# A change to a kernel

A Trainium2 kernel in raw Bass. Each change is traced through the code before it is run; then its result is given, and at the end why.

## The inputs

From the reference program:

~~~python
D_MODEL = 1024
BATCH = 1
SEQ = 512
DEPTH = 4
DEC_BATCH = 8
DEC_SEQ = 1
PAST_LEN = 2048
PAGE_SIZE = 128
N_MIXERS = 3
N_NSA = (DEPTH + 2) // 3
N_RWKV = (DEPTH + 1) // 3
N_CONV = DEPTH // 3
HEAD_DIM = 64
N_HEADS = D_MODEL // HEAD_DIM
N_KV_HEADS = 4
GROUP = N_HEADS // N_KV_HEADS
KV_W = N_KV_HEADS * HEAD_DIM
CMP_LEN = 32
CMP_STRIDE = 16
CMP_RATIO = CMP_LEN // CMP_STRIDE
CMP_HIDDEN = 2 * HEAD_DIM
SEL_BLOCK = 64
N_SEL = 16
WINDOW = 512
Q_BLOCK = 32
ROPE_THETA = 10000.0
NSA_IN = N_HEADS * HEAD_DIM + 6 * KV_W + 3 * N_HEADS
RWKV_HEAD = 64
RWKV_HEADS = D_MODEL // RWKV_HEAD
DECAY_LORA = 64
AAA_LORA = 64
GATE_LORA = 128
GN_EPS = RWKV_HEAD * 1e-5
CONV_W = 31
D_FF = -(-8 * D_MODEL // (3 * 256)) * 256
RMS_EPS = 1e-6
LN_EPS = 1e-5
kernel_name = 'hybrid_nsa_rwkv7_conformer_step'
~~~

The reference program's inputs, by name, type and shape:

~~~text
x_prompt: float32 [1, 512, 1024]
x_sample: float32 [8, 1, 1024]
cache_nsa: float32 [2, 160, 128, 4, 4, 64]
cache_nsa_win: float32 [2, 8, 512, 2, 4, 64]
state_rwkv_wkv: float32 [1, 8, 16, 64, 64]
state_rwkv_shift: float32 [1, 8, 1024]
state_conv: float32 [1, 8, 30, 1024]
page_table: int32 [8, 16]
norms: float32 [4, 2, 1024]
ffn_w_gu: float32 [4, 1024, 5632]
ffn_w_down: float32 [4, 2816, 1024]
nsa_w_in: float32 [2, 1024, 2608]
nsa_q_norm: float32 [2, 64]
nsa_k_norm: float32 [2, 3, 64]
nsa_cmp_pe: float32 [2, 2, 32, 64]
nsa_cmp_w1: float32 [2, 2, 32, 64, 128]
nsa_cmp_w2: float32 [2, 2, 128, 64]
nsa_w_out: float32 [2, 1024, 1024]
rwkv_mix: float32 [1, 6, 1024]
rwkv_w_rkv: float32 [1, 3, 1024, 1024]
rwkv_w0: float32 [1, 1024]
rwkv_w1: float32 [1, 1024, 64]
rwkv_w2: float32 [1, 64, 1024]
rwkv_a0: float32 [1, 1024]
rwkv_a1: float32 [1, 1024, 64]
rwkv_a2: float32 [1, 64, 1024]
rwkv_g1: float32 [1, 1024, 128]
rwkv_g2: float32 [1, 128, 1024]
rwkv_k_k: float32 [1, 1024]
rwkv_k_a: float32 [1, 1024]
rwkv_r_k: float32 [1, 16, 64]
rwkv_ln_w: float32 [1, 1024]
rwkv_ln_b: float32 [1, 1024]
rwkv_w_out: float32 [1, 1024, 1024]
conv_w_pw1: float32 [1, 1024, 2048]
conv_b_pw1: float32 [1, 2048]
conv_w_dw: float32 [1, 31, 1024]
conv_b_dw: float32 [1, 1024]
conv_ln_w: float32 [1, 1024]
conv_ln_b: float32 [1, 1024]
conv_w_pw2: float32 [1, 1024, 1024]
conv_b_pw2: float32 [1, 1024]
~~~

## The kernel

This version passes the check below. Parts that the changes do not touch are left out, as marked.

~~~python
from contextlib import ExitStack
import concourse.bass as bass
from concourse import mybir
import numpy as np
F32 = mybir.dt.float32
F32R = mybir.dt.float32r
I32 = mybir.dt.int32
ALU = mybir.AluOpType
ACT = mybir.ActivationFunctionType
AXX = mybir.AxisListType.X
P = 128
D = 1024
KC = D // P
SEQ = 512
NB = 8
T = SEQ + NB
HALF = T // 2
# ... lines 18 to 20 left out
HD = 64
NH = 16
NG = 4
KVW = NG * HD
PROJ = D + 6 * KVW + 3 * NH
PAST = 2048
PAGE = 128
NPAGE = PAST // PAGE
# ... lines 29 to 35 left out
        self.sem = sem
        self.base = 0
    def at(self, n):
        return self.base + n
    def close(self, n):
        self.base += n
class Core:
    def __init__(self, nc, ctx, io):
        self.nc, self.ctx, self.io = nc, ctx, io
        self.signals, self.kept, self.idle = {}, {}, []
        self.uid = 0
    def sig(self, name, pool_dma=False):
        found = self.kept if pool_dma else self.signals
        if name not in found:
            if self.idle and not pool_dma:
                found[name] = self.idle.pop()
            else:
                self.uid += 1
                found[name] = Signal(self.ctx.enter_context(self.nc.semaphore(f"{name}_{self.uid}")))
        return found[name]
# ... lines 56 to 61 left out
    def link(self, ins):
        self.n += 1
        ins.then_inc(self.done.sem, 1)
        self.eng.wait_ge(self.done.sem, self.done.at(self.n))
    def close(self):
        self.done.close(self.n)
def tiles(core, stage):
    nc = core.nc
    def sb(name, shape, dt=F32):
        core.uid += 1
        return stage.enter_context(nc.sbuf_tensor(f"{name}_{core.uid}", shape, dt))
    def ps(name, shape, dt=F32):
        core.uid += 1
        return stage.enter_context(nc.psum_tensor(f"{name}_{core.uid}", shape, dt))
    return sb, ps
# ... lines 77 to 79 left out
        mm = pe.matmul(ps[:, a, 0:HALF], core.ones[:, :], core.ssq[:, a * HALF:(a + 1) * HALF], start=True, stop=True)
# ... lines 81 to 129 left out
class SplitWeights:
    def __init__(self, core, sb, name, kn, width=P, raw=None, used=None, per=1):
# ... lines 132 to 141 left out
    def cut_hi(self, act, kn, n0, j=0, step=0, width=P):
# ... lines 143 to 147 left out
    def cut_lo(self, eng, kn, n0, j=0, step=0, width=P):
# ... lines 149 to 152 left out
    def products(self, pe, out, src_hi, src_lo, k0, kn, first, last, n0, j=0, step=0,
# ... lines 154 to 156 left out
        for a in range(2):
            cols = slice(a * HALF, (a + 1) * HALF)
# ... lines 159 to 166 left out
    def close(self, n):
        for u in range(2):
            self.raw_in[u].close(16 * ((n + 1 - u) // 2))
        for s in (self.hi_ready, self.lo_ready) + ((self.used,) if self.per == 1 else ()):
            s.close(n)
# ... lines 172 to 183 left out
        sb, ps = tiles(core, stage)
# ... lines 185 to 323 left out
def linear_pe(core, pe, slots, src, acc, n, first, K=KC):
# ... lines 325 to 346 left out
def split_linear_pe(core, pe, w, hi, lo, acc, n, n0=0):
# ... lines 348 to 352 left out
def split_linear_dve(core, dve, w, acc, n, n0=0, bias=None):
# ... lines 354 to 370 left out
def conv_stage(core, _):
    nc, io = core.nc, core.io
# ... lines 373 to 385 left out
    with ExitStack() as stage:
        sb, ps = tiles(core, stage)
        sq = sb("sq", [P, KC, T])
# ... lines 389 to 455 left out
        def _(act):
# ... lines 457 to 461 left out
            for c in range(KC):
                w.cut_hi(act, KC, 2 * c + 2)
                act.wait_ge(gsc_ready.sem, gsc_ready.at(c + 1))
                act.activation(gate[c % 2][:, :], gate[c % 2][:, :], ACT.Sigmoid,
                               bias=par[:, B_GATE, c:c + 1]).then_inc(sig_ready.sem, 1)
# ... lines 467 to 593 left out
MIX = ["k_k", "k_a", "r_k", "ln_w", "ln_b", "w0", "a0", "mix0", "mix1", "mix2", "mix3", "mix4", "mix5"]
def rwkv_project(core, stage, r, k, v, s, a, par):
    nc, io = core.nc, core.io
# ... lines 597 to 602 left out
    with ExitStack() as inner:
        sb, ps = tiles(core, inner)
# ... lines 605 to 611 left out
        up = [sb("up_w", [64, D]), sb("up_a", [64, D]), sb("up_g", [P, D])]
        low = [sb("low_w", [64, T]), sb("low_a", [64, T]), sb("low_g", [P, T])]
# ... lines 614 to 658 left out
        def _(act):
# ... lines 660 to 668 left out
            for n in range(3 * KC):
# ... lines 670 to 674 left out
                if m < 2:
                    bias = par[:, MIX.index(("w0", "a0")[m]), c:c + 1]
# ... lines 677 to 714 left out
def rwkv_prepare(core, stage, r, kk, k, v, s, a, wc, par):
    nc, io = core.nc, core.io
    names = ("kk_ready", "kksq_ready", "nsum_ready", "norm_ready", "inv_ready", "bc_ready", "kkn_ready", "cs_ready",
             "dcs_ready", "exp_ready", "exp_used", "rk_ready", "dot_ready", "bonus_ready")
    sg = {n: core.sig("rwkv_" + n) for n in names}
    const_in, stored = core.sig("rwkv_const_in"), core.sig("rwkv_bonus_stored")
    with ExitStack() as inner:
        sb, ps = tiles(core, inner)
# ... lines 723 to 727 left out
        sq = [sb(f"sq{u}", [P, T]) for u in range(2)]
# ... lines 729 to 855 left out
def rwkv_sample(core, stage, r, kk, k, v, s, a):
    nc, io = core.nc, core.io
    tr_ready, tok_ready = core.sig("rws_tr_ready"), core.sig("rws_tok_ready")
    spilled, vec_in, state_in = core.sig("rws_spilled"), core.sig("rws_vec_in"), core.sig("rws_state_in")
# ... lines 860 to 862 left out
    with ExitStack() as inner:
        sb, ps = tiles(core, inner)
        tok = sb("tok", [NB, 6, D])
        vec = sb("vec", [P, 6, HD])
        S = sb("S", [P, HD, HD])
# ... lines 868 to 874 left out
        R, W, K, V, KK, B = range(6)
# ... lines 876 to 944 left out
    nc, io = core.nc, core.io
# ... lines 946 to 949 left out
    sg = {n: core.sig("rwc_" + n) for n in names}
# ... lines 951 to 959 left out
        sb, ps = tiles(core, inner)
# ... lines 961 to 970 left out
        bank = ps("bank", [P, 8, 512])
        A_BANK, U_BANK, X_BANK, Y_BANK = 6, 0, 2, 3
        block = inner.enter_context(nc.Block())
        def at(name, n):
            return sg[name].sem, sg[name].at(n)
# ... lines 976 to 1188 left out
def rwkv_finish(core, stage, y, par):
    nc, io = core.nc, core.io
    names = ("mean_ready", "yc_ready", "sq_ready", "var_ready", "std_ready", "inv_ready", "bc_ready", "n_ready",
             "ln_ready", "bonus_done", "z_full", "z_hi", "z_ready")
    sg = {n: core.sig("rwf_" + n) for n in names}
    in_, bonus_in, lin_used = core.sig("rwf_in"), core.sig("rwf_bonus_in"), core.sig("lin_used")
    with ExitStack() as inner:
        sb, ps = tiles(core, inner)
# ... lines 1197 to 1200 left out
        sq = [sb(f"sq{u}", [P, T]) for u in range(2)]
# ... lines 1202 to 1305 left out
def rwkv_stage(core, _):
    with ExitStack() as stage:
        sb, _ps = tiles(core, stage)
# ... lines 1309 to 1321 left out
HG = NH // NG
CMP_LP = 16
SEG = 16
NSEG_P = SEQ // SEG
NC_P = NSEG_P - 1
NSEG_S = PAST // SEG
NC_S = NSEG_S - 1
NSLC = PAST // HD + 1
NSEL = 16
Q_COL, KV_COL, GATE_COL = 0, D, D + 6 * KVW
NWT = 4
NK = NPAGE + NWT
PGC = 2 * NG * 8 * 8
# ... lines 1335 to 1337 left out
    nc, io = core.nc, core.io
# ... lines 1339 to 1348 left out
        sb, ps = tiles(core, inner)
# ... lines 1350 to 1356 left out
        bank = ps("bank", [P, 8, 512])
# ... lines 1358 to 1467 left out
def nsa_heads(core, j, proj, qnT, qrT, kT, qblk, oT):
    nc, io = core.nc, core.io
    names = ("gain", "sq", "ss", "rt", "kd", "rope", "inv", "krope", "tr", "tr_done")
    sg = {n: core.sig("nsh_" + n) for n in names}
    in_, stored = core.sig("nsh_in"), core.sig("nsh_stored")
    NTT = NT + 1
    with ExitStack() as inner:
        sb, ps = tiles(core, inner)
        cos, sin = sb("cos", [P, NTT, HD]), sb("sin", [P, NTT, HD])
        gq, gk = sb("gq", [P, HD]), sb("gk", [P, 2, HD])
        sq = [core.hT[:].rearrange("p k t -> p (k t)")[:, 24 * HD * u:24 * HD * (u + 1)].rearrange("p (h d) -> p h d", d=HD)
              for u in range(2)]
        ss = [sb(f"ss{u}", [P, 24]) for u in range(2)]
# ... lines 1481 to 1485 left out
        bank = ps("bank", [P, 8, 512])
# ... lines 1487 to 1520 left out
        def _(pe):
# ... lines 1522 to 1540 left out
            for i in range(2):
                for c in range(8):
                    gp, n = c // HG, c % HG
# ... lines 1544 to 1554 left out
        def _(act):
            def squares(t):
                n = rows_of(t)
                if t >= 2:
                    act.wait_ge(sg["ss"].sem, sg["ss"].at(t - 1))
                act.activation(sq[t % 2][0:n, 0:NH], q_of(t), ACT.Square)
                act.activation(sq[t % 2][0:n, NH:24].rearrange("p (a g) d -> p a g d", a=2), k_of(t), ACT.Square
                               ).then_inc(sg["sq"].sem, 1)
            squares(0)
            for t in range(NTT):
# ... lines 1565 to 1567 left out
                act.wait_ge(sg["ss"].sem, sg["ss"].at(t + 1))
                act.activation(ss[t % 2][0:n, :], ss[t % 2][0:n, :], ACT.Sqrt, bias=core.col("eps_rms")[0:n],
                               scale=1.0 / HD).then_inc(sg["rt"].sem, 1)
# ... lines 1571 to 1582 left out
        half = HD // 2
        @block.gpsimd
        def _(pool):
            chain = Chain(core, pool, "pool_chain")
            for i in range(2):
                pool.memset(qblk[i][:], 0.0).then_inc(sg["gain"].sem, 1)
# ... lines 1589 to 1618 left out
        def _(dve):
# ... lines 1620 to 1623 left out
            def sums(t):
                n = rows_of(t)
                dve.wait_ge(sg["sq"].sem, sg["sq"].at(t + 1))
                dve.tensor_reduce(ss[t % 2][0:n, :], sq[t % 2][0:n], AXX, ALU.add).then_inc(sg["ss"].sem, 1)
            sums(0)
            for t in range(NTT):
# ... lines 1630 to 1636 left out
                dve.wait_ge(sg["rt"].sem, sg["rt"].at(t + 1))
# ... lines 1638 to 1658 left out
def nsa_compress_prompt(core, j, w1, w2, pe_emb, bias, g0, kcT, vc):
    nc, io = core.nc, core.io
    names = ("b", "b_done", "tr", "tr_done", "h", "h_done", "o", "v_done", "sq", "ss", "rt", "kn", "t", "t_done")
    sg = {n: core.sig("ncp_" + n) for n in names}
    in_ = core.sig("ncp_in")
    with ExitStack() as inner:
        sb, ps = tiles(core, inner)
# ... lines 1666 to 1668 left out
        hid = sb("hid", [P, 2, NG, NC_P])
        kn, sq = sb("kn", [NC_P, NG, HD]), sb("sq", [NC_P, NG, HD])
        kd = core.hT[:].rearrange("p k t -> p (k t)")[0:NC_P, 2048:2048 + 2 * KVW].rearrange(
            "p (g e d) -> p g e d", g=NG, e=2)
        ss = sb("ss", [NC_P, NG])
        bank = ps("bank", [P, 8, 512])
        block = inner.enter_context(nc.Block())
        def at(n, c):
            return sg[n].sem, sg[n].at(c)
# ... lines 1678 to 1683 left out
        def _(pe):
# ... lines 1685 to 1690 left out
            for n in range(64):
                s, g, lp = n // 32, n // 8 % NG, n % 8
# ... lines 1693 to 1698 left out
            for s in range(2):
                for i in range(CMP_LP):
                    r, lp = i // 8, i % 8
# ... lines 1702 to 1704 left out
            pe.wait_ge(*at("h_done", 2))
# ... lines 1706 to 1710 left out
            pe.wait_ge(*at("kn", 1))
# ... lines 1712 to 1717 left out
        def _(act):
            act.wait_ge(*at("b", 1))
            act.activation(bias[:, :], bank[:, 4, 0:2], ACT.Copy).then_inc(sg["b_done"].sem, 1)
            for i in range(4):
                act.wait_ge(*at("tr", i + 1))
                act.activation(segT[:, i // 2, 2 * (i % 2):2 * (i % 2) + 2].rearrange("p g l n -> p (g l n)"),
                               bank[:, i, :], ACT.Copy).then_inc(sg["tr_done"].sem, 1)
            act.wait_ge(*at("b_done", 1))
            for s in range(2):
                act.wait_ge(*at("h", s + 1))
                act.activation(hid[:, s].rearrange("p g n -> p (g n)"), bank[:, 5 + s, 0:NG * NC_P], ACT.Silu,
                               bias=bias[:, s:s + 1]).then_inc(sg["h_done"].sem, 1)
            act.wait_ge(*at("o", 1))
            act.activation(vc[:], bank[0:NC_P, 7, 256:512].rearrange("p (g d) -> p g d", d=HD), ACT.Copy
                           ).then_inc(sg["v_done"].sem, 1)
            act.activation(sq[:], bank[0:NC_P, 7, 0:256].rearrange("p (g d) -> p g d", d=HD), ACT.Square
                           ).then_inc(sg["sq"].sem, 1)
            act.wait_ge(*at("ss", 1))
            act.activation(ss[:], ss[:], ACT.Sqrt, bias=core.col("eps_rms")[0:NC_P], scale=1.0 / HD
                           ).then_inc(sg["rt"].sem, 1)
            act.wait_ge(*at("t", 1))
            act.activation(kcT[:].rearrange("p g n -> p (g n)"), bank[:, 0, 0:NG * NC_P], ACT.Copy
                           ).then_inc(sg["t_done"].sem, 1)
        @block.vector
        def _(dve):
            chain = Chain(core, dve, "dve_chain")
            dve.wait_ge(*at("sq", 1))
            dve.tensor_reduce(ss[:], sq[:], AXX, ALU.add).then_inc(sg["ss"].sem, 1)
            dve.wait_ge(*at("rt", 1))
# ... lines 1747 to 1752 left out
            ins.then_inc(sg["kn"].sem, 1)
# ... lines 1754 to 1762 left out
    nc, io = core.nc, core.io
    names = ("s", "smax", "exp")
    sg = {n: core.sig("nac_" + n) for n in names}
    in_ = core.sig("nac_in")
    with ExitStack() as inner:
        sb, ps = tiles(core, inner)
        madd, mone = sb("madd", [P, NT, NC_P]), sb("mone", [P, NT, NC_P])
        mx, den = [sb(f"mx{u}", [P, 2, HP]) for u in range(2)], [sb(f"den{u}", [P, 2, HP]) for u in range(2)]
        bank = ps("bank", [P, 8, 512])
        block = inner.enter_context(nc.Block())
        def at(n, c):
            return sg[n].sem, sg[n].at(c)
# ... lines 1775 to 1826 left out
        sg[n].close(NT)
    core.end_stage()
def nsa_attend_causal(core, proj, qrT, kT, pc, vc, oT):
# ... lines 1830 to 1836 stand in the diff
    jobs, first_job, last_job = [], [], []
    for u, (t, g, br) in enumerate(units):
        first_job.append(len(jobs))
# ... lines 1840 to 1855 left out
    with ExitStack() as inner:
        sb, ps = tiles(core, inner)
# ... lines 1858 to 1862 left out
        nm = sb("nm", [P, NS])
# ... lines 1864 to 1869 left out
        def at(n, c):
            return sg[n].sem, sg[n].at(c)
# ... lines 1872 to 1875 left out
            if b < 0:
                return bt[0:NC_P, n % 2, :], pcT[u // 2 % 2][0:NC_P, :]
            return bt[:, n % 2, :], prT[n % NPT][:, :]
# ... lines 1879 to 1884 stand in the diff
                t, g, br = units[i // 4]
                e, c = i % 2, 2 * g + i % 4 // 2
                if i >= NS:
                    pe.wait_ge(*at("exp", i - NS + 1))
                d = slice(64 * e, 64 * e + 64)
                pe.matmul(bs[:, i % NS, 0:P * (t + 1)], qrT[d, c, P * t:P * t + P], kT[d, br * NG + g, 0:P * (t + 1)],
                          start=True, stop=True).then_inc(sg["s"].sem, 1)
            def turn(n):
# ... lines 1893 to 1898 left out
                for hh in range(HG):
                    cols = slice(P * (hh % 2 * 2 + hh // 2), P * (hh % 2 * 2 + hh // 2) + P)
# ... lines 1901 to 1930 left out
        def _(act):
            for i, n in order():
                if n is None:
# ... lines 1934 to 1940 left out
                    act.activation(pr[u % NPR][:, hh, 0:P * (t + 1)], bs[:, i % NS, 0:P * (t + 1)], ACT.Exp,
                                   bias=nm[:, i % NS:i % NS + 1], accum_out=den[u % 2][:, hh:hh + 1]
                                   ).then_inc(sg["exp"].sem, 1)
                elif n % 2:
# ... lines 1945 to 1953 left out
                    act.activation(dst, src, ACT.Copy).then_inc(sg["pa"].sem, 1)
        @block.gpsimd
        def _(pool):
# ... lines 1957 to 1960 left out
            for u in range(NU):
# ... lines 1962 to 1964 left out
                pool.tensor_tensor(x, x, coef[u % 2][:, :].rearrange("p (h o) -> p h o", o=1)
                                   .broadcast_to([P, HG, P * (t + 1)]), ALU.mult).then_inc(sg["scaled"].sem, 1)
# ... lines 1967 to 2014 left out
            chain.close()
    in_.close(16)
    total = {"s": 4 * NU, "mask": 4 * NU, "max": 4 * NU, "exp": 4 * NU, "coef": NU, "scaled": NU, "tr": NJ,
# ... lines 2018 to 2023 stand in the diff
        self.pt = sb("pt", [1, NB * NPAGE], I32)
        self.c2s, self.grp = sb("c2s", [NC_S, NSLC]), sb("grp", [P, P])
        self.keep, self.force = sb("keep", [P, NSLC]), sb("force", [P, NSLC])
        self.own = sb("own", [P, NB])
        self.q, self.gate = sb("q", [P, HD]), sb("gate", [P, 3])
def page_loader(pt, src, dst, landed, b, first, end, step=4):
    def load(eng):
        with eng.Fori(first // step, end // step) as p:
            for i in range(step):
                page = eng.value_load(pt[0:1, bass.ds(p * step + i + NPAGE * b, 1)], min_val=0, max_val=src.shape[0] - 1)
# ... lines 2034 to 2042 stand in the diff
    pg_in = [core.sig(f"nss_pg_in{u}") for u in range(2)]
# ... lines 2044 to 2050 stand in the diff
        kcT = sb("kcT", [P, 2, NC_S])
        bh = [ps(f"bh{u}", [P, 512]) for u in range(2)]
        bs, bo, btc = ps("bs", [P, NPAGE // 4, 512]), ps("bo", [P, 512]), ps("btc", [P, 512])
        bt, bc = btc[:, 0:2 * NC_S], btc[:, 2 * NC_S:2 * NC_S + NH]
# ... lines 2055 to 2060 stand in the diff
        def _(sync):
            sync.dma_start(pt[:], io["page_table"]).then_inc(pt_in.sem, 16)
            sync.wait_ge(pt_in.sem, pt_in.at(16))
            for b in range(NB):
                if b >= 2:
# ... lines 2066 to 2072 stand in the diff
            new = io["s_new"].rearrange("(s g) b d -> s (g b) d", g=NG)
            for i in range(4):
                for n in range(HG):
                    pool.dma_start((new_k, new_v)[i % 2][n::HG, i // 2, :], new[i]).then_inc(new_in.sem, 16)
            pool.dma_start(local.q[:], io["s_q"].rearrange("g b (n d) -> (g b n) d", d=HD)).then_inc(new_in.sem, 16)
            pool.dma_start(local.gate[:], io["s_g3"].rearrange("g b (n j) -> (g b n) j", j=3)).then_inc(new_in.sem, 16)
# ... lines 2079 to 2081 left out
            pool.wait_ge(new_in.sem, new_in.at(16 * (4 * HG + 7)))
        @block.tensor
        def _(pe):
            def compress(b):
                pe.wait_ge(*at("h_done", 4 * b + 4))
                if b:
                    pe.wait_ge(*at("v_done", b))
                    pe.wait_ge(*at("kn", b))
# ... lines 2090 to 2094 left out
            def turn(b):
                pe.wait_ge(*at("kn", b + 1))
                if b:
                    pe.wait_ge(*at("t_done", b))
                for gp in range(2):
                    mm = pe.transpose(bt[:, gp * NC_S:(gp + 1) * NC_S], kn[:, 2 * gp:2 * gp + 2, :],
                                      core.ident[0:NC_S, 0:NC_S])
                mm.then_inc(sg["t"].sem, 1)
            def score(b):
                pe.wait_ge(*at("t_done", b + 1))
                if b:
                    pe.wait_ge(*at("c_done", b))
# ... lines 2107 to 2112 stand in the diff
                for q in range(4):
                    s, gp = q // 2, q % 2
# ... lines 2115 to 2130 stand in the diff
                    for g in range(NG):
                        mm = pe.matmul(bs[32 * g:32 * g + 32, q, :].rearrange("p (k n) -> p k n", k=4), qz[:, g, b, :],
                                       pages[u][:, 4 * q:4 * q + 4, PGC + g // 2 * P:PGC + (g // 2 + 1) * P],
                                       start=(b == 0), stop=(b == NB - 1))
                mm.then_inc(sg["sc"].sem, 1)
            for step in (compress, turn, score):
                step(NB - 1)
        @block.scalar
        def _(act):
            def compress(b):
                act.wait_ge(*at("o", b + 1))
                if b:
                    act.wait_ge(*at("ss", b))
                act.activation(sq[:], bo[0:NC_S, 0:256].rearrange("p (g d) -> p g d", d=HD), ACT.Square
                               ).then_inc(sg["sq"].sem, 1)
                act.activation(vcs[:, b, :], bo[0:NC_S, 256:512], ACT.Copy).then_inc(sg["v_done"].sem, 1)
                act.wait_ge(*at("ss", b + 1))
                act.activation(ss[:], ss[:], ACT.Sqrt, bias=core.col("eps_rms")[0:NC_S], scale=1.0 / HD
                               ).then_inc(sg["rt"].sem, 1)
            def turn(b):
                act.wait_ge(*at("t", b + 1))
                act.activation(kcT[:], bt[:, 0:2 * NC_S].rearrange("p (g c) -> p g c", g=2), ACT.Copy
                               ).then_inc(sg["t_done"].sem, 1)
            def score(b):
                act.wait_ge(*at("c", b + 1))
                act.activation(Sc[:, :].rearrange("p (g b n) -> p g b n", g=NG, b=NB)[:, :, b, :],
# ... lines 2157 to 2162 stand in the diff
                    n = 4 * b + q
# ... lines 2164 to 2174 stand in the diff
                step(NB - 1)
        @block.vector
        def _(dve):
            chain = Chain(core, dve, "dve_chain")
            dve.memset(qz[:], 0.0).then_inc(sg["qz"].sem, 1)
            dve.wait_ge(*at("qz", 1))
            for g in range(NG):
                d = slice(64 * (g % 2), 64 * (g % 2) + 64)
# ... lines 2183 to 2189 stand in the diff
                chain.link(dve.reciprocal(ss[:], ss[:]))
                if b:
                    dve.wait_ge(*at("t", b))
                chain.link(dve.tensor_tensor(kn[:], bo[0:NC_S, 0:256].rearrange("p (g d) -> p g d", d=HD),
                                             ss[:].rearrange("p (g o) -> p g o", o=1).broadcast_to([NC_S, NG, HD]),
# ... lines 2195 to 2207 stand in the diff
    names = ("scT", "nmx", "ecmp", "p", "pT", "pT_done", "blk", "blk_done", "grp", "win", "nm", "masked", "exp", "e",
# ... lines 2209 to 2221 stand in the diff
        wV.append(wkf[:, NK * P + NPAGE * KVW:NK * P + NK * KVW].rearrange("p (k n) -> p k n", n=KVW))
        pc, pT = sb("pc", [P, NC_S]), sb("pT", [NC_S, 2, P])
        small = sb("small", [P, 20])
        den = sb("den", [P, 5])
# ... lines 2226 to 2232 stand in the diff
        fin, fin2 = sb("fin", [P, HD]), sb("fin2", [P, 2, HD])
        probT = wkf[:, 0:NK * P].rearrange("p (k n) -> p k n", n=P)
        bank = ps("bank", [P, 8, 512])
        block = inner.enter_context(nc.Block())
        NMX, DEN_C, R_C, SN, M, EN, DEN, RD, NM, WN = (slice(0, 1), slice(1, 2), slice(2, 3), slice(3, 5), slice(5, 7),
                                                       slice(7, 9), slice(9, 11), slice(11, 13), slice(13, 15), slice(15, 17))
# ... lines 2239 to 2241 left out
        def at(n, c=1):
            return sg[n].sem, sg[n].at(c)
        def y_of(b, window):
            return (2 * (b // 2) + window) * HD
        def load_values(eng, b, first, end):
# ... lines 2247 to 2264 stand in the diff
            act.activation(pc[:, :], bank[:, 0, 0:NC_S], ACT.Exp, bias=small[:, NMX], accum_out=small[:, DEN_C]
                           ).then_inc(sg["ecmp"].sem, 1)
            for i in range(2):
                act.wait_ge(*at("pT", i + 1))
                act.activation(pT[:, i, :], bank[0:NC_S, 1, i * P:(i + 1) * P], ACT.Copy).then_inc(sg["pT_done"].sem, 1)
                if i == 0:
                    act.wait_ge(*at("blk"))
                    act.activation(blk[:, :], bank[:, 2, 0:NSLC], ACT.Copy).then_inc(sg["blk_done"].sem, 1)
            act.wait_ge(*at("nm"))
            for i in range(4):
                act.wait_ge(*at("masked", i + 1))
                act.activation(past[:, QP * i:QP * (i + 1)], past[:, QP * i:QP * (i + 1)], ACT.Exp, bias=small[:, 13:14],
                               accum_out=den[:, i:i + 1]).then_inc(sg["exp"].sem, 1)
            act.activation(win, win, ACT.Exp, bias=small[:, 14:15], accum_out=den[:, 4:5]).then_inc(sg["exp"].sem, 1)
            act.activation(small[:, EN], small[:, EN], ACT.Exp).then_inc(sg["e"].sem, 1)
            for i in range(0, NK // 4, 2):
# ... lines 2281 to 2287 stand in the diff
            act.wait_ge(*at("turned"))
            act.activation(o[:, :], bank[:, 3, 0:P], ACT.Copy).then_inc(sg["o_done"].sem, 1)
        @block.tensor
        def _(pe):
            pe.transpose(bank[:, 0, 0:NC_S], Sc[:, :], core.ident[0:NC_S, 0:NC_S]).then_inc(sg["scT"].sem, 1)
            pe.wait_ge(*at("p"))
            pe.transpose(bank[0:NC_S, 1, 0:P], pc[:, :], core.ident[:, :]).then_inc(sg["pT"].sem, 1)
            pe.wait_ge(*at("pT_done"))
            pe.matmul(bank[:, 2, 0:NSLC], pT[:, 0, :], local.c2s[:, :], start=True, stop=True).then_inc(sg["blk"].sem, 1)
            pe.wait_ge(*at("blk_done"))
            pe.matmul(bank[:, 2, 64:64 + NSLC], local.grp[:, :], blk[:, :], start=True, stop=True).then_inc(sg["grp"].sem, 1)
            pe.wait_ge(*at("p", 2))
            pe.transpose(bank[0:NC_S, 1, P:2 * P], pc[:, :], core.ident[:, :]).then_inc(sg["pT"].sem, 1)
# ... lines 2301 to 2322 left out
            for b in range(NB):
# ... lines 2324 to 2326 left out
                pe.wait_ge(v_in[u].sem, v_in[u].at(16 * (NPAGE + 1) * (b // NVS + 1)))
# ... lines 2328 to 2339 left out
        def _(dve):
# ... lines 2341 to 2346 left out
            dve.tensor_reduce(small[:, NMX], bank[:, 0, 0:NC_S], AXX, ALU.max, negate=True).then_inc(sg["nmx"].sem, 1)
# ... lines 2348 to 2374 left out
            dve.tensor_tensor(small[:, EN], small[:, SN], small[:, M], ALU.subtract).then_inc(sg["nm"].sem, 1)
            for i in range(4):
                part, n = blocks[:, 8 * i:8 * i + 8, :], [P, 8, HD]
# ... lines 2378 to 2409 left out
                ins = dve.scalar_tensor_tensor(out=fin2[:, e, :], in0=y[1], scalar=rd[:, 1, NB - 1:NB], in1=fin[:, :],
                                               op0=ALU.mult, op1=ALU.add)
            ins.then_inc(sg["out"].sem, 1)
# ... lines 2413 to 2418 stand in the diff
        sg[n].close({"p": 2, "pT": 2, "pT_done": 2, "masked": 4, "exp": 5, "wT": 5, "wT_act": 3, "wT_dve": 2, "pv": NB,
                     "taken": NB - 1}.get(n, 1))
    core.end_stage()
def nsa_out(core, j, oT, o):
    nc, io = core.nc, core.io
    hi_done, lo_done = core.sig("nso_hi"), core.sig("nso_lo")
    lin_used = core.sig("lin_used")
    with ExitStack() as inner:
        sb, ps = tiles(core, inner)
        o_hi, o_lo = sb("o_hi", [P, KC, T], F32R), sb("o_lo", [P, KC, T], F32R)
        w = SplitWeights(core, sb, "nso_w", KC)
        sq = [sb(f"sq{u}", [P, T]) for u in range(2)]
# ... lines 2431 to 2443 left out
        def _(act):
            for c in range(KC):
                act.activation(o_hi[:, c, 0:SEQ], oT[:, c, :], ACT.Copy).then_inc(hi_done.sem, 1)
# ... lines 2447 to 2475 left out
        s.close(KC + 2)
    core.end_stage()
def nsa_stage(core, layer):
# ... lines 2479 to 2484 stand in the diff
        bias, g0 = sb("cmp_bias", [P, 2]), sb("cmp_gain", [P, HD])
        qblk = [sb(f"qblk{i}", [P, 2, NB, 8]) for i in range(2)]
        with ExitStack() as prompt:
            sbp, _ps = tiles(core, prompt)
# ... lines 2489 to 2495 left out
            with ExitStack() as early:
                sbe, _ps = tiles(core, early)
                qnT, kcT = sbe("qnT", [P, HP, SEQ]), sbe("kcT", [P, NG, NC_P])
                nsa_heads(core, j, proj, qnT, qrT, kT, qblk, oT)
                nsa_compress_prompt(core, j, w1, w2, pe_emb, bias, g0, kcT, vc)
                nsa_attend_compressed(core, proj, qnT, kcT, pc)
            nsa_attend_causal(core, proj, qrT, kT, pc, vc, oT)
        Sc, vcs = sb("Sc", [NC_S, P]), sb("vcs", [NC_S, NB, KVW])
        prob = sb("prob", [P, NK * P])
# ... lines 2505 to 2514 stand in the diff
def begin_stage(core):
    nc, io = core.nc, core.io
# ... lines 2517 to 2522 stand in the diff
    core.gains = sb("gains", [P, 2 * DEPTH, KC])
    core.ones = sb("ones", [P, P])
    core.ident = sb("ident", [P, P])
    core.cols = sb("cols", [P, len(CONST_COLS)])
    core.col = lambda name: core.cols[:, CONST_COLS.index(name):CONST_COLS.index(name) + 1]
    loaded, squared, added = (core.sig("begin_" + n) for n in ("loaded", "squared", "added"))
    x_in = [core.sig(f"begin_x_in{i}") for i in range(4)]
    with ExitStack() as stage:
        block = stage.enter_context(nc.Block())
        @block.sync
        def _(sync):
            for i in range(4):
                sync.dma_start(core.xT[:, 2 * i:2 * i + 2], io["xT"][:, 2 * i:2 * i + 2]).then_inc(x_in[i].sem, 16)
# ... lines 2536 to 2538 left out
            sync.dma_start(core.cols[:], io["c_cols"]).then_inc(loaded.sem, 16)
            sync.wait_ge(loaded.sem, loaded.at(64))
        @block.scalar
        def _(act):
            for k in range(KC):
                if k % 2 == 0:
                    act.wait_ge(x_in[k // 2].sem, x_in[k // 2].at(16))
                act.activation(core.hT[:, k, :], core.xT[:, k, :], ACT.Square).then_inc(squared.sem, 1)
        @block.vector
        def _(dve):
            for k in range(1, KC):
# ... lines 2550 to 2552 left out
                dve.tensor_tensor(core.ssq[:, :], core.ssq[:, :], core.hT[:, k, :], ALU.add).then_inc(added.sem, 1)
# ... lines 2554 to 2559 left out
def end_stage(core):
    nc, io = core.nc, core.io
    stored = core.sig("end_stored")
    with ExitStack() as stage:
        block = stage.enter_context(nc.Block())
        @block.sync
        def _(sync):
            sync.dma_start(io["yT"], core.xT[:]).then_inc(stored.sem, 16)
# ... lines 2568 to 2572 left out
        core = Core(nc, ctx, io)
# ... lines 2574 to 2579 left out
def chunked(w, k, n):
    K, N = w.shape[-2:]
# ... lines 2582 to 2621 left out
    for m, (down, up) in enumerate(((rwkv_w1, rwkv_w2), (rwkv_a1, rwkv_a2), (rwkv_g1, rwkv_g2))):
# ... lines 2623 to 2632 left out
    a["c_level"] = np.stack([(s >> l + 1 == t >> l + 1) & ((t >> l) % 2 == 1) & ((s >> l) % 2 == 0)
                             for l in range(LEVELS)], 1).astype(np.float32)
def nsa_layouts(a, cache_nsa, cache_nsa_win, page_table, nsa_w_in, nsa_q_norm, nsa_k_norm, nsa_cmp_pe, nsa_cmp_w1,
# ... lines 2636 to 2643 stand in the diff
    w = cache_nsa_win.reshape(n, NB, NWT, P, 2, KVW)
    a["cache_win"] = cache_nsa_win.reshape(n, NB, NWT * P, 2 * KVW)
    a["cache_wkT"] = w[:, :, :, :, 0].reshape(n, NB, NWT, P, 2, P).transpose(0, 1, 5, 4, 2, 3)
    a["cache_wv"] = w[:, :, :, :, 1].transpose(0, 1, 3, 2, 4)
    a["nsa_w_in"] = nsa_w_in.reshape(n, KC, P, PROJ).transpose(0, 2, 1, 3)
# ... lines 2649 to 2656 left out
    half = HD // 2
# ... lines 2658 to 2676 left out
    a["c_own"] = (i[:, None] // HG % NB == np.arange(NB)[None, :]).astype(f)
OUTPUTS = {"yT": (P, KC, T), "conv_prompt": (P, KC, HIST), "conv_sample": (P, KC, NB, HIST), "shift_out": (P, KC, NB + 1),
           "wkv_prompt": (P, HP, HD), "wkv_sample": (NB * NH, HD, HD),
# ... lines 2680 to 2686 stand in the diff
    y, shift = tokens(o["yT"]), tokens(o["shift_out"])
    wkv = o["wkv_prompt"].reshape(2, HD, HP, HD).transpose(2, 0, 3, 1).reshape(1, 1, NH, HD, HD)
    return tuple(np.ascontiguousarray(v) for v in (
        y[None, 0:SEQ], y[SEQ:T, None],
        o["rows_prompt"].reshape(2, 1, SEQ, 4, NG, HD), o["rows_sample"].reshape(2, NB, 1, 4, NG, HD),
        o["win_prompt"].reshape(2, 1, SEQ, 2, NG, HD), o["win_sample"].reshape(2, NB, SEQ, 2, NG, HD),
# ... lines 2693 to 2701 left out
    io = {}
    for name, a in arrays.items():
        io[name] = nc.dram_tensor(f"in_{name}", a.shape, _mybir.dt.from_np(a.dtype), kind="ExternalInput").ap()
    for name, shape in OUTPUTS.items():
        io[name] = nc.dram_tensor(f"out_{name}", shape, F32, kind="ExternalOutput").ap()
    for name, shape in SCRATCH.items():
        io[name] = nc.dram_tensor(name, shape, F32, kind="Internal").ap()
# ... lines 2709 to 2711 left out
~~~

## The check

Each version is built for the chip and then run in the instruction-level simulator with its race detector on. The run must end, and the outputs must be finite and agree with the reference within bounds. A version can fail by a data race, a semaphore race, a deadlock, NaN or inf, wrong values, a read of memory that it has not written, or a refusal by the build. The simulator fills memory that was never written with NaN and refuses most reads of bytes that still belong to an earlier tile.

## Change 1, to the kernel above

~~~diff
--- before.py
+++ after.py
@@ -1830,7 +1830,7 @@
     nc, io = core.nc, core.io
     names = ("s", "mask", "max", "exp", "coef", "scaled", "tr", "pd", "pa", "pv", "o_done", "zero")
     sg = {n: core.sig("nat_" + n) for n in names}
-    in_ = core.sig("nat_in")
+    in_, spilled = core.sig("nat_in"), core.sig("nat_spilled")
     units = [(t, g, br) for t in range(NT) for g in range(NG) for br in range(2)]
     NU = len(units)
     NS, NPR, NPT, LAG = 4, 3, 4, 2
@@ -1879,6 +1879,8 @@
         @block.sync
         def _(sync):
             sync.dma_start(diag[:], io["c_causal"]).then_inc(in_.sem, 16)
+            sync.dma_start(io["s_x"], core.xT[:]).then_inc(spilled.sem, 16)
+            sync.wait_ge(spilled.sem, spilled.at(16))
         @block.tensor
         def _(pe):
             def scores(i):
@@ -2018,6 +2020,7 @@
              "pd": (NJ + 1) // 2, "pa": NJ // 2, "pv": NJ, "o_done": NU // 2, "zero": 4}
     for n, c in total.items():
         sg[n].close(c)
+    spilled.close(16)
     core.end_stage()
 class SampleConsts:
     def __init__(self, core, sb):
@@ -2034,9 +2037,11 @@
                 eng.dma_start(dst[:, bass.ds(p * step + i, 1), :], src[bass.ds(page, 1)].rearrange("o p n -> p o n")
                               ).then_inc(landed.sem, 16)
     return load
-def nsa_sample_scores(core, j, w1, w2, bias, g0, qblk, qz, Sc, vcs, prob, new_k, new_v, local, V0, wV0):
+def nsa_sample_scores(core, j, w1, w1_lo, w2, bias, g0, qblk, qz, Sc, vcs, prob, new_k, new_v, local, pages0, pages0_lo,
+                      V0, wV0):
     nc, io = core.nc, core.io
-    names = ("h", "h_done", "sc", "sc_done", "o", "v_done", "sq", "ss", "rt", "kn", "t", "t_done", "c", "c_done", "qz")
+    names = ("h", "h_done", "sc", "sc_done", "o", "v_done", "sq", "ss", "rt", "kn", "t", "t_done", "c", "c_done", "qz", "up", "low",
+             "w_up", "w_low", "even")
     sg = {n: core.sig("nss_" + n) for n in names}
     pt_in, new_in = core.sig("nss_pt_in"), core.sig("nss_new_in", pool_dma=True)
     v0_in = core.sig("nsv_v_in0", pool_dma=True)
@@ -2044,7 +2049,12 @@
     with ExitStack() as inner:
         sb, ps = tiles(core, inner)
         pt = local.pt
-        pages = [sb(f"pages{u}", [P, NPAGE, PGC + 2 * P]) for u in range(2)]
+        with ExitStack() as once:
+            pages1_lo = tiles(core, once)[0]("pages1_lo", [P, NPAGE, PGC + 2 * P], F32R)
+        pages, pages_lo = [pages0, sb("pages1", [P, NPAGE, PGC + 2 * P])], [pages0_lo, pages1_lo]
+        w1_hi = core.h_upper[:, 0:2 * CMP_LP * P].rearrange("p (s i n) -> p s i n", s=2, i=CMP_LP)
+        even = [sb(f"even{u}", [P, 2, NSEG_S // 2 - 1]) for u in range(2)]
+        ring = [core.x_upper[:, 2048 * u:2048 * (u + 1)].rearrange("p (k n) -> p k n", k=NPAGE) for u in range(2)]
         hid = [sb(f"hid{u}", [P, 2, NG, NC_S]) for u in range(2)]
         kn, sq = sb("kn", [NC_S, NG, HD]), sb("sq", [NC_S, NG, HD])
         ss = sb("ss", [NC_S, NG])
@@ -2055,6 +2065,8 @@
         block = inner.enter_context(nc.Block())
         def at(n, c):
             return sg[n].sem, sg[n].at(c)
+        def part(n, half):
+            return slice(NPAGE // 2 * half, NPAGE // 2 * (half + 1)), slice(128 * (n % 4), 128 * (n % 4) + 128)
         def load_pages(eng, b, first, end):
             page_loader(pt, io["cache_kT"][j], pages[b % 2], pg_in[b % 2], b, first, end)(eng)
         @block.sync
@@ -2066,7 +2078,8 @@
                     sync.wait_ge(*at("h", 4 * (b - 1)))
                     sync.wait_ge(*at("sc", b - 1))
                 load_pages(sync, b, 0, NPAGE // 2 if b == 0 else NPAGE)
-            sync.dma_start(wV0[:], io["cache_wv"][j, 0]).then_inc(v0_in.sem, 16)
+            sync.wait_ge(*at("sc", NB - 1))
+            sync.dma_start(wV0, io["cache_wv"][j, 0]).then_inc(v0_in.sem, 16)
             page_loader(pt, io["cache_v"][j], V0, v0_in, 0, 0, NPAGE)(sync)
         @block.gpsimd
         def _(pool):
@@ -2107,6 +2120,7 @@
                 for gp in range(2):
                     mm = pe.matmul(bc[0:NC_S, gp * 8:gp * 8 + 8], kcT[:, gp, :], qblk[0][:, gp, b, :], start=True, stop=True)
                 mm.then_inc(sg["c"].sem, 1)
+            pe.wait_ge(*at("w_low", 1))
             for b in range(NB):
                 u = b % 2
                 pe.wait_ge(pg_in[u].sem, pg_in[u].at(16 * NPAGE * (b // 2 + 1)))
@@ -2115,16 +2129,19 @@
                     n = 4 * b + q
                     if n >= 2:
                         pe.wait_ge(*at("h_done", n - 1))
-                    o = bh[n % 2][:, 0:2 * (NSEG_S + 1)].rearrange("p (g c) -> p g c", g=2)
-                    x = pages[u][:, :, 0:PGC].rearrange("p pg (s g l n) -> p s g l pg n", s=2, g=NG, l=8)
+                    x_lo = pages_lo[u][:, :, 128 * q:128 * q + 128].rearrange("p pg (l x n) -> p l x pg n", l=8, x=4)
+                    x_hi = ring[n % 2].rearrange("p pg (l x n) -> p l x pg n", l=8, x=4)
+                    pe.wait_ge(*at("low", 2 * n + 2))
                     for i in range(CMP_LP):
                         r, lp = i // 8, i % 8
-                        mm = pe.matmul(o[:, :, 1 - r:1 - r + NSEG_S].rearrange("p g (pg n) -> p g pg n", n=8),
-                                       w1[:, s, i, :], x[:, s, 2 * gp:2 * gp + 2, lp], start=(i == 0),
-                                       stop=(i == CMP_LP - 1), skip_group_check=True)
+                        for m, (w, x) in enumerate(((w1_lo, x_hi), (w1_hi, x_lo), (w1_hi, x_hi))):
+                            mm = pe.matmul(bh[n % 2][:, 128 * (1 - r):128 * (1 - r) + 256]
+                                           .rearrange("p (x pg n) -> p x pg n", x=4, pg=NPAGE),
+                                           w[:, s, i, :], x[:, lp], start=(i == 0 and m == 0),
+                                           stop=(i == CMP_LP - 1 and m == 2), skip_group_check=True)
                     mm.then_inc(sg["h"].sem, 1)
-                    if b and q < 3:
-                        (compress, turn, score)[q](b - 1)
+                    if b and q != 1:
+                        (compress, None, turn, score)[q](b - 1)
                 if b == 0:
                     pe.wait_ge(*at("qz", 2))
                 for q in range(NPAGE // 4):
@@ -2157,6 +2174,18 @@
                                bc[0:NC_S, 0:NH].rearrange("p (g n) -> p g n", g=NG), ACT.Copy).then_inc(sg["c_done"].sem, 1)
             act.wait_ge(pt_in.sem, pt_in.at(16))
             load_pages(act, 0, NPAGE // 2, NPAGE)
+            act.activation(w1_hi, w1[:], ACT.Copy).then_inc(sg["w_up"].sem, 1)
+            def upper(n):
+                b, u = n // 4, n // 4 % 2
+                if n % 4 == 0:
+                    act.wait_ge(pg_in[u].sem, pg_in[u].at(16 * NPAGE * (b // 2 + 1)))
+                if n >= 2:
+                    act.wait_ge(*at("h", n - 1))
+                for half in range(2):
+                    pg, cols = part(n, half)
+                    act.activation(ring[n % 2][:, pg, :], pages[u][:, pg, cols], ACT.Copy).then_inc(sg["up"].sem, 1)
+            for n in range(2):
+                upper(n)
             for b in range(NB):
                 for q in range(4):
                     s, gp = q // 2, q % 2
@@ -2164,11 +2193,16 @@
                     act.wait_ge(*at("h", n + 1))
                     if q == 0 and b >= 2:
                         act.wait_ge(*at("o", b - 1))
-                    act.activation(hid[b % 2][:, s, 2 * gp:2 * gp + 2, :],
-                                   bh[n % 2][:, 0:2 * (NSEG_S + 1)].rearrange("p (g c) -> p g c", g=2)[:, :, 1:NSEG_S],
-                                   ACT.Silu, bias=bias[:, s:s + 1]).then_inc(sg["h_done"].sem, 1)
-                    if b and q < 3:
-                        (compress, turn, score)[q](b - 1)
+                    out = hid[b % 2][:, s, 2 * gp:2 * gp + 2, :]
+                    act.activation(out[:, :, 0:NC_S:2], bh[n % 2][:, 128:256].rearrange("p (g m) -> p g m", g=2), ACT.Silu,
+                                   bias=bias[:, s:s + 1])
+                    if n + 2 < 4 * NB:
+                        upper(n + 2)
+                    act.wait_ge(*at("even", n + 1))
+                    act.activation(out[:, :, 1:NC_S:2], even[n % 2][:], ACT.Silu, bias=bias[:, s:s + 1]
+                                   ).then_inc(sg["h_done"].sem, 1)
+                    if b and q != 1:
+                        (compress, None, turn, score)[q](b - 1)
             act.wait_ge(*at("sc", NB))
             act.activation(prob[:, 0:PAST], bs[:].rearrange("p q n -> p (q n)"), ACT.Copy).then_inc(sg["sc_done"].sem, 1)
             for step in (compress, turn, score):
@@ -2183,7 +2217,16 @@
                 ins = dve.tensor_copy(qz[d, g].rearrange("p b (c n) -> p (b c) n", n=HG)[:, 0:NB * NB:NB + 1, :],
                                       qblk[1][d, g // 2, :, HG * (g % 2):HG * (g % 2) + HG])
             ins.then_inc(sg["qz"].sem, 1)
-            for b in range(NB):
+            dve.wait_ge(*at("w_up", 1))
+            dve.tensor_tensor(w1_lo[:], w1[:], w1_hi.bitcast(F32), ALU.subtract).then_inc(sg["w_low"].sem, 1)
+            def lower(n):
+                u = n // 4 % 2
+                for half in range(2):
+                    pg, cols = part(n, half)
+                    dve.wait_ge(*at("up", 2 * n + half + 1))
+                    dve.tensor_tensor(pages_lo[u][:, pg, cols], pages[u][:, pg, cols], ring[n % 2][:, pg, :].bitcast(F32),
+                                      ALU.subtract).then_inc(sg["low"].sem, 1)
+            def norm(b):
                 dve.wait_ge(*at("sq", b + 1))
                 dve.tensor_reduce(ss[:], sq[:], AXX, ALU.add).then_inc(sg["ss"].sem, 1)
                 dve.wait_ge(*at("rt", b + 1))
@@ -2195,13 +2238,28 @@
                                              ALU.mult))
                 dve.tensor_tensor(kn[:], kn[:], g0[0:NC_S, :].rearrange("p (o d) -> p o d", o=1)
                                   .broadcast_to([NC_S, NG, HD]), ALU.mult).then_inc(sg["kn"].sem, 1)
+            def evens(n):
+                a, c = (bh[n % 2][:, 256 * i:256 * i + 128].rearrange("p (g m) -> p g m", g=2) for i in range(2))
+                dve.wait_ge(*at("h", n + 1))
+                chain.link(dve.tensor_copy(even[n % 2][:], c[:, :, 0:NSEG_S // 2 - 1]))
+                dve.tensor_tensor(even[n % 2][:], even[n % 2][:], a[:, :, 1:NSEG_S // 2], ALU.add).then_inc(sg["even"].sem, 1)
+            for n in range(4 * NB + 2):
+                if n >= 2:
+                    if n >= 4:
+                        dve.wait_ge(*at("h_done", n - 3))
+                    evens(n - 2)
+                if n < 4 * NB:
+                    lower(n)
+                if n % 4 == 2 and 4 < n < 4 * NB:
+                    norm(n // 4 - 1)
+            norm(NB - 1)
             chain.close()
     pt_in.close(16)
     new_in.close(16 * (4 * HG + 7))
     for u in range(2):
         pg_in[u].close(16 * NPAGE * NB // 2)
     for n in names:
-        sg[n].close({"h": 4 * NB, "h_done": 4 * NB, "sc_done": 1, "qz": 2}.get(n, NB))
+        sg[n].close({"h": 4 * NB, "h_done": 4 * NB, "sc_done": 1, "qz": 2, "up": 8 * NB, "low": 8 * NB, "even": 4 * NB, "w_up": 1, "w_low": 1}.get(n, NB))
     core.end_stage()
 def nsa_sample_attend(core, j, qz, Sc, vcs, prob, kn, vn, local, V, wV, o):
     nc, io = core.nc, core.io
@@ -2209,13 +2267,13 @@
              "wT", "wT_act", "wT_dve", "cmp", "pv", "taken", "out", "turned", "o_done")
     sg = {n: core.sig("nsv_" + n) for n in names}
     wk_in, before_in = core.sig("nsv_wk_in", pool_dma=True), core.sig("nsv_before_in", pool_dma=True)
-    NVS = len(V) + 3
+    NVS = len(V) + 1
+    x_back = core.sig("nsv_x_back", pool_dma=True)
     v_in = [core.sig(f"nsv_v_in{u}", pool_dma=True) for u in range(NVS)]
     pt, q, gate = local.pt, local.q, local.gate
     with ExitStack() as inner:
         sb, ps = tiles(core, inner)
-        V = V + [sb(f"V{u}", [P, NPAGE, KVW]) for u in range(len(V), NVS - 1)]
-        wV = wV + [sb(f"wV{u}", [P, NWT, KVW]) for u in range(len(wV), NVS - 1)]
+        V, wV = list(V), list(wV)
         wk = sb("wk", [P, NB, 2, NWT * P])
         wkf = wk[:].rearrange("p b g n -> p (b g n)")
         V.append(wkf[:, NK * P:NK * P + NPAGE * KVW].rearrange("p (k n) -> p k n", n=KVW))
@@ -2226,7 +2284,8 @@
         rd = sb("rd", [P, 2, NB])
         blk, score, top = sb("blk", [P, NSLC]), sb("score", [P, NSLC]), sb("top", [P, NSLC - 1])
         before = sb("before", [P, NSLC, NSLC])
-        gt, eq = sb("gt", [P, NSLC, NSLC]), sb("eq", [P, NSLC, NSLC])
+        gt, eq = (core.xT[:].rearrange("p k t -> p (k t)")[:, NSLC * NSLC * i:NSLC * NSLC * (i + 1)]
+                  .rearrange("p (a b) -> p a b", a=NSLC) for i in range(2))
         madd = sb("madd", [P, NSLC])
         prod = sb("prod", [P, 2, HD])
         mine_c = sb("mine_c", [P, NB, HD])
@@ -2247,18 +2306,24 @@
             page_loader(pt, io["cache_v"][j], V[b % NVS], v_in[b % NVS], b, first, end)(eng)
         @block.sync
         def _(sync):
-            for b in range(1, NB):
+            for b in (*range(1, NVS - 2), *range(NVS - 1, NB)):
                 if b == NVS - 1:
                     sync.wait_ge(*at("win"))
                 if b >= NVS:
                     sync.wait_ge(*at("pv", b - NVS + 1))
-                sync.dma_start(wV[b % NVS][:], io["cache_wv"][j, b]).then_inc(v_in[b % NVS].sem, 16)
-                load_values(sync, b, 0, NPAGE if b < 3 else NPAGE // 2)
+                sync.dma_start(wV[b % NVS], io["cache_wv"][j, b]).then_inc(v_in[b % NVS].sem, 16)
+                load_values(sync, b, 0, NPAGE if b < NVS - 1 else NPAGE // 2)
         @block.gpsimd
         def _(pool):
             pool.dma_start(before[:], io["c_before"]).then_inc(before_in.sem, 16)
             for b in range(NB):
                 pool.dma_start(wk[:, b], io["cache_wkT"][j, b].rearrange("p g t n -> p g (t n)")).then_inc(wk_in.sem, 16)
+            b = NVS - 2
+            pool.dma_start(wV[b], io["cache_wv"][j, b]).then_inc(v_in[b].sem, 16)
+            load_values(pool, b, 0, NPAGE)
+            pool.wait_ge(*at("nm"))
+            pool.dma_start(core.xT[:], io["s_x"]).then_inc(x_back.sem, 16)
+            pool.wait_ge(x_back.sem, x_back.at(16))
         @block.scalar
         def _(act):
             act.wait_ge(*at("nmx"))
@@ -2281,7 +2346,7 @@
                 act.wait_ge(*at("wT", i + 1))
                 act.activation(probT[:, 4 * i:4 * i + 4, :].rearrange("p k n -> p (k n)"), bank[:, 3 + i, :], ACT.Copy
                                ).then_inc(sg["wT_act"].sem, 1)
-            for b in range(3, NB):
+            for b in range(NVS - 1, NB):
                 if b >= NVS:
                     act.wait_ge(*at("pv", b - NVS + 1))
                 load_values(act, b, NPAGE // 2, NPAGE)
@@ -2413,6 +2478,7 @@
             chain.close()
     wk_in.close(16 * NB)
     before_in.close(16)
+    x_back.close(16)
     for u in range(NVS):
         v_in[u].close(16 * (NPAGE + 1) * len(range(u, NB, NVS)))
     for n in names:
@@ -2479,6 +2545,10 @@
     j = layer // 3
     with ExitStack() as stage:
         sb, _ps = tiles(core, stage)
+        with ExitStack() as once:
+            sbo, _ps = tiles(core, once)
+            sbo("before_w1", [P, KC * SEQ + P])
+            w1_lo = sbo("cmp_w1_lo", [P, 2, CMP_LP, P], F32R)
         oT, o = sb("oT", [P, KC, SEQ]), sb("o", [P, P])
         w1, w2 = sb("cmp_w1", [P, 2, CMP_LP, P]), sb("cmp_w2", [P, 2, HD])
         pe_emb = sb("pe_emb", [P, 2, CMP_LP])
@@ -2505,10 +2575,16 @@
         qz = sb("qz", [P, NG, NB, 32])
         kn, vn = sb("new_k", [P, 2, HD]), sb("new_v", [P, 2, HD])
         local = SampleConsts(core, sb)
-        V = [core.hT[:].rearrange("p k t -> p (k t)")[:, 0:NPAGE * KVW].rearrange("p (k n) -> p k n", k=NPAGE),
-             w1[:].rearrange("p s i n -> p (s i n)").rearrange("p (k n) -> p k n", k=NPAGE)]
-        wV = [sb("wV0", [P, NWT, KVW])]
-        nsa_sample_scores(core, j, w1, w2, bias, g0, qblk, qz, Sc, vcs, prob, kn, vn, local, V[0], wV[0])
+        with ExitStack() as once:
+            pages_lo = tiles(core, once)[0]("pages_lo", [P, NPAGE, PGC + 2 * P], F32R)
+        pages = sb("pages", [P, NPAGE, PGC + 2 * P])
+        room = pages[:].rearrange("p k n -> p (k n)")
+        VN, WN = NPAGE * KVW, NWT * KVW
+        V = [room[:, 0:VN], room[:, VN:2 * VN], core.hT[:].rearrange("p k t -> p (k t)")[:, 0:VN],
+             w1[:].rearrange("p s i n -> p (s i n)")]
+        V = [x.rearrange("p (k n) -> p k n", k=NPAGE) for x in V]
+        wV = [room[:, 2 * VN + WN * u:2 * VN + WN * (u + 1)].rearrange("p (k n) -> p k n", k=NWT) for u in range(4)]
+        nsa_sample_scores(core, j, w1, w1_lo, w2, bias, g0, qblk, qz, Sc, vcs, prob, kn, vn, local, pages, pages_lo, V[0], wV[0])
         nsa_sample_attend(core, j, qz, Sc, vcs, prob, kn, vn, local, V, wV, o)
         nsa_out(core, j, oT, o)
 CONST_COLS = ["eps_rms", "eps_ln", "eps_gn", "neg_half_exp", "one", "tiny"]
@@ -2517,6 +2593,8 @@
     ctx = core.ctx
     def sb(name, shape, dt=F32):
         return ctx.enter_context(nc.sbuf_tensor(name, shape, dt))
+    with ExitStack() as once:
+        core.x_upper, core.h_upper = (once.enter_context(nc.sbuf_tensor(n, [P, KC * T], F32R)) for n in ("x_upper", "h_upper"))
     core.xT = sb("xT", [P, KC, T])
     core.hT = sb("hT", [P, KC, T])
     core.ssq = core.hT[:, 0, :]
@@ -2636,8 +2714,8 @@
                 nsa_cmp_w2, nsa_w_out, **rest):
     n, pool = cache_nsa.shape[:2]
     a["page_table"] = page_table.reshape(1, NB * NPAGE)
-    c = cache_nsa[:, :, :, 0:2].reshape(n, pool, 8, 8, 2, 2, NG, HD)
-    cmp_ = c.transpose(0, 1, 4, 7, 5, 6, 3, 2).reshape(n, pool, P, PGC)
+    c = cache_nsa[:, :, :, 0:2].reshape(n, pool, 4, 2, 8, 2, 2, 2, 2, HD)
+    cmp_ = c.transpose(0, 1, 5, 9, 6, 7, 4, 3, 8, 2).reshape(n, pool, P, PGC)
     ks = cache_nsa[:, :, :, 2].reshape(n, pool, P, 2, 2, HD).transpose(0, 1, 4, 5, 3, 2).reshape(n, pool, P, 2 * P)
     a["cache_kT"] = np.concatenate([cmp_, ks], 3)
     a["cache_v"] = cache_nsa[:, :, :, 3].reshape(n, pool, P, KVW)
@@ -2680,7 +2758,7 @@
            "rows_prompt": (2, SEQ, 4 * KVW), "rows_sample": (2, NB, 4 * KVW), "win_prompt": (2, SEQ, 2 * KVW),
            "win_sample": (2, NB, SEQ, 2 * KVW)}
 SCRATCH = {"s_gate": (P, KC, T), "s_bonus": (P, KC, T), "s_vec": (NB, 6, D), "s_y": (NB, D),
-           "s_new": (4 * NG, NB, HD), "s_q": (NG, NB, HG * HD), "s_g3": (NG, NB, HG * 3)}
+           "s_x": (P, KC, T), "s_new": (4 * NG, NB, HD), "s_q": (NG, NB, HG * HD), "s_g3": (NG, NB, HG * 3)}
 def results(o):
     def tokens(v):
         return v.transpose(2, 1, 0).reshape(v.shape[2], D)
~~~

### Trace

1. Diff in order.
 - `nsa_attend_causal`: sync spills `core.xT` to `s_x` on `spilled`.
 - `nsa_sample_scores`: new signals `up`, `low`, `w_up`, `w_low`, `even`. `pages` comes from outside, with F32R twins `pages_lo`, `w1_lo`, `w1_hi` (in `h_upper`) and `ring` (in `x_upper`). `wV0`/`V0` loads wait on `sc`.
 - PE: three products per tap, new `bh` columns, steps at q 0, 2, 3.
 - ACT: `upper`, even outputs, odd outputs. DVE: `w1_lo`, `lower`, `evens`, `norm`.
 - `nsa_sample_attend`: four V slots plus one in `wkf`, slot 3 loaded by pool, `gt`/`eq` in xT, xT restored on `x_back`.
 - `nsa_stage`, `begin_stage`: aliases through closed stacks. Host: `cache_kT` order, `s_x`.

2. Do the twins overlay the right bytes? `x_upper` and `h_upper` are each KC*T = 4160 words, released, then `xT` and `hT` of 4160 words each follow. `before_w1` is 8*512+128 = 4224 words, equal to `oT` 4096 plus `o` 128, so `w1_lo` lies on `w1`. `pages_lo` and `pages` are allocated from the same point, `pages1_lo` and `pages1` likewise. The printed stack order gives matching addresses.

3. Host layout. Token in a page = 16*segment + 2*l + r. The new reshape splits the segment as (4, parity 2) and the channels as s, gp, g2, HD. Transpose (0,1,5,9,6,7,4,3,8,2) gives partition (r,d), free (s, gp, l, parity, g2, 4). PGC = 512, so q = 2s+gp starts at 128q. Inside, l = 8, x = 4, n = 4. `x[:, lp]` is [P,4,16,4] = 256 columns, matching the 256-column slice of `bh`.

4. Arithmetic in the bank. i = 0..7 (r = 0) writes columns 128:384; i = 8..15 (r = 1) writes 0:256. Even segments fill the first 128 and odd ones the second. Columns 128:256 hold even seg m with r=0 plus odd seg m with r=1, which is output 2m, 64 values. Odd output 2m+1 is column 256+m plus column 0+(m+1), 63 values, exactly what `c[:, :, 0:63]` and `a[:, :, 1:64]` take. The only start is at i=0, m=0. The Trainium skill's PSUM page says that clears the bank's written bits, after which a matmul without it overwrites where clear and adds where set. At i=8 columns 0:128 are first overwritten, then added to; 128:256 are added to. Correct values.

5. High/low split. `upper(n)` writes `ring[n % 2]`, inc `up` twice; `lower(n)` waits 2n+1 and 2n+2, then subtracts in place into the F32R view. PE waits `low` at 2n+2. `w1_hi` gives `w_up`, then `w_low`, and PE waits `w_low` before the loop. Every operand has a writer before its first read. lo·hi + hi·lo + hi·hi drops only the lo·lo term. Both matmul operands are F32R.

6. Reuse of buffers. ring: `upper(n)` for n>=2 waits `h` at n-1, so conv n-2 is finished and with it `lower(n-2)`. even: `evens(k)` runs in DVE trip k+2 after `h_done` k-1, so ACT has read buffer k-2. bh: conv n waits `h_done` n-1, whose increment sits on ACT's second activation, after `even`. pages: sync for b waits `h` 4(b-1) and `sc` b-1, ordering PE and, through `low`, ACT and DVE.

7. Can it deadlock? n=0,1: uppers precede the loop, DVE trips 0 and 1 lower them. n=4: PE needs `h_done` 3, `low` 10, then compress(0) needs `h_done` 4. ACT at 4 runs upper(6), waits `even` 5, which DVE trip 6 supplies; ACT compress(0) incs `sq` and waits `ss`; DVE reaches norm(0) in trip 6 after lower(6). PE at 6 has `low` 14 before norm, then turn(0) waits `kn` 1. ACT at n=6 needs pages of b=2 for upper(8); sync needs `h` 4 and `sc` 1, both earlier on PE. Last: trips 32 and 33 do evens 30 and 31, norm(6) ran at trip 30, norm(7) follows. Totals: up 64, low 64, even 32. No cycle.

8. PSUM bank sharing. After `h` n+1, ACT reads `bh[n % 2][:, 128:256]`, and DVE waits on the same `h` n+1 before reading columns 256:384 and 0:128 of the same bank. Does anything order them? The first activation has no increment, and `even` only holds ACT's second, which reads SBUF. So two engines may read one bank at once. The Trainium skill's PSUM page states that ScalarE read with VectorE read on one bank and quadrant collides on the chip. The bytes are disjoint and both are reads, so no data hazard exists by bytes; whether the check flags this is not shown.

9. V slots. room is 16*768 = 12288 words = 2*4096 + 4*1024. V0 and wV0 load into pages0 after `sc` 7, when batch 6, the last even one, is finished. NVS = 4+1 = 5 as before. sync takes 1, 2, 4..7, pool takes 3, ACT the second halves of 4..7. Batch 3's slot gets 17*16, only from pool; the close formula agrees. w1 and hT are free once the scores block ends.

10. xT. The spill completes before the causal block ends, and no printed line there writes xT. ring overwrites it afterwards. `gt`/`eq` use 2*1089 words. pool waits `nm` before restoring, then waits `x_back` in the block. The lines that use `gt`/`eq` are left out; their place before `nm` fits the later `masked` loop. x_back is a pool-kept signal.

11. Space. In the scores stage `wV0` (4096 B) leaves and `even` adds 1008 B. In attend, 2*(16384+4096) plus 4096 plus 8712 B leave against pages' 49152 B. In `nsa_out` the pages remain held; the total cannot be formed from printed lines, a rough figure staying just below the limit.

12. Weighing. Values, semaphore counts and aliasing close. The riskiest access is step 8's pair of same-bank reads by ACT and DVE, which no line orders. It touches disjoint columns and is read against read, so it fails only if the detector treats bank sharing between readers as a conflict. The forecast is a pass, with a bank conflict as the main alternative.

Verdict before the run: it passes the check (chance of passing: 64 in 100).

### Result

The version failed with a data race.

~~~text
PsumBankConflict: PSUM bank conflict (core 0): Activation READ(bh0_126) and the earlier DVE READ(bh0_126) both use PSUM bank 0, partitions 0-31, and nothing orders them: the earlier instruction is DVE instruction #539 and engine Activation is only synchronized with DVE instructions through #536.
Prior Instruction I-8206 : DVE TensorCopy wait:S[begin_added_3]>=111 out=[dt.float32@even0_118_set:[[126, 128], [1, 126]]] in=[dt.float32@bh0_126_set+256:[[512, 128], [64, 2], [1, 63]]]  update:S[dve_chain_131]++1
Current Instruction I-7876 : ACT Activation wait:S[begin_added_3]>=111 out=[dt.float32@hid0_120_set:[[1016, 128], [127, 2], [2, 64]]] in=[dt.float32@bh0_126_set+128:[[512, 128], [1, 128]], dt.float32@cmp_bias_15_set:[[2, 128], [1, 1]], 1, 0] func=ActivationFunctionType.Silu 
~~~

## Trying a fix

Step 8 found this. I-8206 is `evens` copying columns 256:384 of `bh0_126`, I-7876 the first Silu reading 128:256. That Silu precedes ACT's wait on `even`, so ACT knows DVE only through #536, not #539. Moving it behind that wait supplies the order without a new signal.

~~~diff
--- before.py
+++ after.py
@@ -2195,9 +2195,9 @@
                         act.wait_ge(*at("o", b - 1))
                     out = hid[b % 2][:, s, 2 * gp:2 * gp + 2, :]
-                    act.activation(out[:, :, 0:NC_S:2], bh[n % 2][:, 128:256].rearrange("p (g m) -> p g m", g=2), ACT.Silu,
-                                   bias=bias[:, s:s + 1])
                     if n + 2 < 4 * NB:
                         upper(n + 2)
                     act.wait_ge(*at("even", n + 1))
+                    act.activation(out[:, :, 0:NC_S:2], bh[n % 2][:, 128:256].rearrange("p (g m) -> p g m", g=2), ACT.Silu,
+                                   bias=bias[:, s:s + 1])
                     act.activation(out[:, :, 1:NC_S:2], even[n % 2][:], ACT.Silu, bias=bias[:, s:s + 1]
                                    ).then_inc(sg["h_done"].sem, 1)
~~~

`even` at n+1 follows both DVE reads of the bank, and `evens(n + 2)` waits `h_done` n+1, behind ACT's read. The moved Silu carries no increment and no wait changes its place among ACT's increments, so counts, space and freedom from deadlock stay as they were. The `bo` and `btc` readers are already ordered. What remains is a later fault hidden by this one, such as the early restore of `xT` or the pool-issued value slot. Chance of passing: 80 in 100.

The patched version passed the check.

The run confirms that one reordering clears the conflict and that no later fault was hidden behind it in the simulator; the patched version was not run on a chip. It cures the fault for every value of `n`. What it gives up is the freedom of ACT's first Silu to run beside the two DVE reads, which was the fault itself. `upper(n + 2)` still runs ahead of the wait, and no part of the change is lost.

## Why change 1 failed

The deciding rule comes from the message and the Trainium skill's PSUM page: two engines must not use one bank × 32-partition quadrant at once, reads and disjoint columns included. In the kernel before the change, the printed readers of `bh` were ACT alone, so `h` was enough.

A chip can be harmed where the two reads overlap in time: the skill page measured ScalarE-read with VectorE-read collisions giving status 1004 and mostly wrong data.

The trace in hindsight. Step 8 found the exact pair and then went wrong in weighing it: "whether the check flags this is not shown". The check lists "a data race" among its failures, and the skill page cited in the same step counts reads against reads. Step 12 then let disjoint columns and read against read carry the forecast to a pass. The printed lines already settled it: nothing holds ACT's first activation and `evens` apart for any `n`, so the finding was the forecast, not an "alternative".

What step 6 says of `bh` holds, but it covers only PE's next write, not the two readers between the same two writes. The patched version built, so the space left open in step 11 was no obstacle.

To carry over. When a change gives one quadrant of a PSUM bank a second engine that reads or writes it, check that the two engines' accesses are ordered against each other, not only each against the matmul; a shared wait on the producer lets them collide in one bank and quadrant, even on disjoint columns.
